# A change to a kernel

A Trainium2 kernel in raw Bass. Each change is traced through the code before it is run; then its result is given, and at the end why.

## The inputs

From the reference program:

~~~python
D_MODEL = 1024
BATCH = 1
SEQ = 256
DEPTH = 1
GRID_W = 64
CTX_LEN = 256
ATTN_WIDTH = 512
N_HEADS = 8
N_KV_HEADS = 2
HEAD_DIM = ATTN_WIDTH // N_HEADS
KV_REP = N_HEADS // N_KV_HEADS
KV_WIDTH = N_KV_HEADS * HEAD_DIM
CONV_WIDTH = D_MODEL - ATTN_WIDTH
CONV_HEADS = 8
CONV_K = 3
MIX_WIDTH = ATTN_WIDTH + CONV_WIDTH
IN_COLS = ATTN_WIDTH + 2 * KV_WIDTH + 3 * CONV_WIDTH
ROPE_THETA = 10000.0
ROPE_AXIS_DIM = HEAD_DIM // 2
ROPE_FREQS = ROPE_AXIS_DIM // 2
Q_BLOCK = 128
N_GROUPS = 4
EXPERTS_PER_GROUP = 8
N_EXPERTS = N_GROUPS * EXPERTS_PER_GROUP
TOP_K = 2
D_EXPERT = 768
MOE_BLOCK = 128
N_MOD = 6
EPS = 1e-6
N_META = 16
CHUNK = 128
PAD = CHUNK - N_META
RET_HEADS = 4
RET_DK = D_MODEL // RET_HEADS
RET_DV = 2 * RET_DK
SB_HEADS = D_MODEL // 64
SB_DH = 64
D_FF = -(-8 * D_MODEL // (3 * 256)) * 256
ROPE_BASE = 10000.0
NORM_EPS = 1e-6
GN_EPS = 1e-5
PROJ_WIDTH = sum(PROJ_SPLIT)
_drawn_inputs = setup_inputs
def setup_inputs(seed=0):
    out = dict(first_inputs(seed))
    for name, value in second_inputs(seed + 1).items():
        if name != "x":
            out[name + "_2"] = value
    return out
def setup_inputs(seed=0):
    import zlib
    import numpy as np
    out = dict(_drawn_inputs(seed))
    spreads = {}
    factors = {'norm1_g': 3.33,
     'q_norm_g': 8.0,
     'k_norm_g': 6.264,
     'attn_out_g': 4.248,
     'conv_out_g': 7.474,
     'norm2_g': 3.214,
     'norm_mix_post_2': 3.342,
     'norm_ffn_pre_2': 3.456,
     'norm_ffn_post_2': 4.617}
    for name, (base, spread) in spreads.items():
        noise = np.random.default_rng([zlib.crc32(name.encode()), seed]).standard_normal(out[name].shape)
        drawn = base * np.exp(spread * noise) if base else spread * noise
        out[name] = __import__('jax').numpy.asarray(drawn.astype(out[name].dtype))
    for name, factor in factors.items():
        out[name] = (out[name] * factor).astype(out[name].dtype)
    return out
~~~

## The kernel

This version passes the check below. Parts that the changes do not touch are left out, as marked.

~~~python
from contextlib import ExitStack
import concourse.bass as bass
import numpy as np
from concourse import mybir
F32 = mybir.dt.float32
I32 = mybir.dt.int32
U32 = mybir.dt.uint32
ALU = mybir.AluOpType
ACT = mybir.ActivationFunctionType
AX = mybir.AxisListType.X
P = 128
D = 1024
KD = D // P
TOK = 256
TT = TOK // P
HEADS, HD, KVH = 8, 64, 2
CV = 4
E, EG, FE = 32, 4, 768
JE = FE // P
CAP = 32
SWEEPS = TOK // CAP
EPS, GN_EPS = 1e-6, 1e-5
BIG = 1e30
SLOT = KD * FE
PAIRS = E // 2
META = 16
LK = META + TOK
RH, RDV, RDK = 4, 512, 256
# ... lines 29 to 31 left out
CW = 512
CSLOT = KD * CW
CSLOTS = 3
DIAG = 3 * P
CA = dict(ident=(0, P), ones=(128, P), before=(256, P), headmean=(384, P), iota=(512, E), iota4p8=(544, EG),
          iota4=(548, EG), steps7=(552, 7), rope_cos=(568, 64), rope_sin=(632, 64), fold=(696, EG + E))
CA_N = 696 + EG + E
# ... lines 39 to 44 left out
NR = 64
RSLOT = KD * 512
N_PAIRS = TT * HEADS // 2
FIRST_STEP, N_UNITS = 11, 38
FO_ROUNDS, FO_TAIL = 4, 16
N_STEPS = SH // 2
def build(nc, A, out):
    ctx = ExitStack()
    with ctx:
        def sem(name):
            return ctx.enter_context(nc.semaphore(name))
        mem = ctx.enter_context(nc.sbuf_tensor("mem", [P, 53000], F32))
        PS = ctx.enter_context(nc.psum_tensor("PS", [P, 8, 512], F32))
        top_idx = ctx.enter_context(nc.sbuf_tensor("top_idx", [P, TT, 8], U32))
        extra_i = ctx.enter_context(nc.sbuf_tensor("extra_i", [P, 1], I32))
# ... lines 60 to 63 left out
            def take(self, *dims):
                n = 1
                for d in dims:
                    n *= d
                o = self.at
                self.at += n
                assert self.at <= self.end, (self.at, self.end)
                return shaped(mem[:, o:o + n], *dims)
        def shaped(ap, *dims):
            if len(dims) == 2:
                return ap.rearrange("p (a b) -> p a b", a=dims[0])
            if len(dims) == 3:
                return ap.rearrange("p (a b c) -> p a b c", a=dims[0], b=dims[1])
            return ap
        def flat(ap):
            return ap.rearrange("p a b -> p (a b)")
        slots = mem[:, 0:6 * SLOT].rearrange("p (s n) -> p s n", s=6)
        keep = Region(6 * SLOT, 53000 - 6 * SLOT)
        consts = keep.take(CA_N)
        K = {n: consts[:, o:o + w] for n, (o, w) in CA.items()}
        ident = K["ident"]
        xrow = keep.take(TT, D)
        vecT = keep.take(VEC_N)
        V = {n: vecT[:, o:o + w] for n, (o, w) in VEC.items()}
        small = keep.take(752)
        at_h2 = keep.at
        probs = keep.take(2, 2, 512)
        gate2 = keep.take(256)
        metaT = keep.take(KD, META)
        diag = keep.take(2, 2, P)
        at_rows = keep.at
        w_kv = keep.take(KD, 256)
        gate1 = keep.take(D)
        mixT = keep.take(KD, TOK)
        at_bias = keep.at
        bias = keep.take(8, P)
        condT = keep.take(KD, 32)
        w_route = keep.take(KD, NR)
        keep.take(256)
        at_expert = keep.at
        xTe = keep.take(2, KD, CAP)
        hTe = keep.take(2, JE, CAP)
# ... lines 106 to 114 stand in the diff
        negmax, psums, precip, mx = sm.take(16), sm.take(16), sm.take(16), sm.take(16)
        hss, hrs = sm.take(20), sm.take(20)
        b_scale, lbias, scT, shT = sm.take(8), sm.take(EG + E), sm.take(8), sm.take(8)
        mhalf, eps_col, gneps = sm.take(1), sm.take(1), sm.take(1)
        bn, mv = sm.take(TT, 6), sm.take(TT, 2)
        logits = sm.take(TT, EG + E)
        gmax, gsum, ed, den = sm.take(TT), sm.take(TT), sm.take(TT), sm.take(TT)
        gexp, gsel = sm.take(TT, EG), sm.take(TT)
        goh, gcand = sm.take(TT, EG), sm.take(TT, EG)
        emask = sm.take(TT, E)
        top8 = sm.take(TT, 8)
        top_e, wts = sm.take(TT, 2), sm.take(TT, 2)
        f_eps, hn_scale = sm.take(TT), sm.take(TT)
        maxc, hit7, extra_f = sm.take(1), sm.take(7), sm.take(1)
        ring = [mem[:, RSLOT * s:RSLOT * s + RSLOT] for s in range(4)] + [None, mem[:, 5 * SLOT:5 * SLOT + RSLOT]]
        temp = Region(4 * RSLOT, 3 * SLOT - 4 * RSLOT)
        qk_sq, rope_tmp, modA = temp.take(640), temp.take(768), temp.take(CW)
        slot3 = Region(3 * SLOT, SLOT)
# ... lines 133 to 136 left out
        slot4 = Region(4 * SLOT, SLOT)
        hT = slot4.take(KD, 512)
        wo_conv = shaped(flat(hT), CV, D)
        xn = slot4.take(2, D)
        qT, kT, vrow = shaped(flat(xn)[:, 0:1024], 4, TOK), flat(xn)[:, 1024:1536], shaped(flat(xn)[:, 1536:2048], 4, P)
        slot5 = Region(5 * SLOT, SLOT)
        wo_att = slot5.take(4, D)
        ctxrow = shaped(flat(wo_att)[:, 0:2 * D], TT, D)
        pT = slot5.take(2, 2, 4 * P)
        junk = flat(probs.rearrange("p a b c -> p (a b) c"))[:, 0:D]
# ... lines 147 to 168 left out
        merged = qR
        vbuf = tail.take(2, TT, RDV)
        vmbuf = tail.take(2, RDV)
        vS, vmS = shaped(vbuf.rearrange("p a b c -> p (a b c)"), TT, D), flat(vmbuf)
        yr = tail.take(2, TT, RDV)
        ysbT = shaped(mem[:, at_expert:at_expert + KD * TOK], KD, TOK)
        gates = tail.take(2 * KD, TOK)
        hnrow = tail.take(2, D)
        gsig = flat(hnrow)
        rot_tmp = flat(hnrow)[:, 0:4 * LK]
        gn_tmp = flat(hnrow)[:, 0:TT * RDV]
        sT = tail.take(RH, DIAG)
        sTm = tail.take(RH, TOK)
        EL = shaped(shared[:, 0:6 * DIAG], 6, DIAG)
        aT = shaped(shared[:, 6 * DIAG:12 * DIAG], 6, DIAG)
        hnT = shaped(mem[:, at_h2:at_h2 + KD * LK], KD, LK)
        rest = Region(at_h2 + KD * LK, at_rows - at_h2 - KD * LK)
        Lm, aTm = rest.take(TOK), rest.take(2, TOK)
        late = Region(at_rows, 3 * D + KD * TOK)
# ... lines 188 to 190 left out
        lateb = Region(at_bias, 8 * P + KD * 32 + KD * NR + 256)
        ff_tmp = lateb.take(2, 2 * TOK)
        final_g = flat(ff_tmp)
        ffnpost = lateb.take(D)
        S = {}
        for n in ("ld_consts ld_x ld_ctx ld_c ld_vec ld_rows cleared set_cond cond_ready "
                  "rstd_done xn_ready xnT_psum xnT_evac vec_psum mod_psum modA_evac modT_psum mods_ready hTc_ready hTx_ready "
                  "ld_vec2 vec2_psum vec2_ready qkv_psum qkv_evac gbgc_psum gbgc_evac u_psum u_evac "
                  "modB_rows modB_out ld_gate2 ld_rowmods qksq_done qksq_sum qk_rstd qk_ready qkT_psum qkT_ready "
# ... lines 200 to 207 stand in the diff
                  "mz_psum splm_done Lm_ready z_psum spl_done L_ready cum_psum m_psum arg_done argm_done aT_ready aTm_ready "
                  "vals_psum ysb_evac gates_sig ro_psum so_psum merge_done mix_psum mixsq_done mix_rstd h_ready ff_psum ff_silu ff_ready "
                  "fo_psum fosq_done fo_rstd out_ready out_done").split():
            S[n] = sem(n)
        w_full = [sem(f"w_full{i}") for i in range(6)]
# ... lines 213 to 219 left out
        columns = {W_KV: (512, 256), W_Q: (0, 512), W_GB: (768, 512), W_GC: (1280, 512), W_U: (1792, 512)}
        freed = {W_Q: ("qkv_psum", 6), W_GB: ("gbgc_psum", 4), W_GC: ("gbgc_psum", 8), W_U: ("u_psum", 4)}
        freed_mod = {W_A: 1, W_B: 5}
        landed, used, slot_of, before_it = {}, [0] * 6, {}, {}
        for n, (kind, i, s) in enumerate(order):
# ... lines 225 to 227 left out
            used[s] += 1
            landed[kind, i] = 16 * used[s]
        used[4] += 1
        used[5] += 2
        w_gate = A["w_gate"].rearrange("e (p c) f -> p e c f", c=KD)
        w_up = A["w_up"].rearrange("e (p c) f -> p e c f", c=KD)
        w_down = A["w_down"].rearrange("e (p j) d -> p e j d", j=JE)
        def chunk(kind, i=0):
            if kind == W_KV:
                return w_kv
# ... lines 238 to 241 left out
        def chunk_landed(eng, kind, i=0):
            eng.wait_ge(w_full[slot_of[kind, i]], landed[kind, i])
# ... lines 244 to 257 left out
        for name, i, first, value in (("sq", 0, 12, 4), ("sk", 0, 14, 8), ("sv", 0, 16, 11), ("sq", 1, 12, 15), ("sk", 1, 14, 19),
                                      ("sv", 1, 16, 22), ("ga", 0, 18, 26), ("ga", 1, 18, 30), ("gb", 0, 20, 34), ("gb", 1, 20, 38)):
# ... lines 260 to 284 left out
        def chunk2_landed(eng, name, i):
            n = C2[name, i]
            before = [len(seconds[m][1]) == 3 for m in range(n % CSLOTS, n + 1, CSLOTS)]
            eng.wait_ge(c_full[n % CSLOTS], 16 * (len(before) + sum(before)))
# ... lines 289 to 300 left out
        def _(sp):
            for kind, i, s in order:
                prior = before_it[kind, i]
                if prior is not None:
                    name, value = ("mod_psum", freed_mod[prior[0]] + prior[1]) if prior[0] in freed_mod else freed[prior[0]]
                    sp.wait_ge(S[name], value)
                if kind == W_A:
                    sp.dma_start(chunk(kind, i), w_mod[:, 2 * i:2 * i + 2, 0:2 * D]).then_inc(w_full[s], 16)
                elif kind == W_B:
                    sp.dma_start(chunk(kind, i), w_mod[:, i, 2 * D:6 * D]).then_inc(w_full[s], 16)
                else:
                    if kind == W_Q:
                        sp.wait_ge(S["xn_ready"], 2)
                    first, width = columns[kind]
                    sp.dma_start(chunk(kind, i), w_in[:, :, first:first + width]).then_inc(w_full[s], 16)
            sp.wait_ge(S["u_psum"], CV)
            sp.dma_start(wo_conv, w_out[:, CV:2 * CV, :]).then_inc(w_full[4], 16)
            sp.wait_ge(S["mod_psum"], 11)
            heads = A["w_out"][0:512, :].rearrange("(g j d) n -> g d j n", g=2, j=4)
            for gg in range(2):
                sp.dma_start(wo_att[64 * gg:64 * gg + 64], heads[gg]).then_inc(w_full[5], 16)
            def load(s, e):
# ... lines 323 to 344 stand in the diff
            with sp.If(extra > 0):
                with sp.Fori(0, extra) as r:
                    with sp.Fori(0, PAIRS) as it:
                        load_pair(it, r * PAIRS + it + (PAIRS - 1))
            sp.wait_ge(S["ye_psum"], extra * E + (E - 1))
            for n, (src, dims, _, _) in enumerate(seconds):
                if n >= CSLOTS:
                    sp.wait_ge(S[seconds[n - CSLOTS][2]], seconds[n - CSLOTS][3])
# ... lines 353 to 355 left out
                dst = shaped(cslots[:, n % CSLOTS, 0:size], *dims)
                parts = [(dst[:, :, u], src[:, :, u]) for u in range(2)] if len(dims) == 3 else [(dst, src)]
                for to, of in parts:
                    sp.dma_start(to, of).then_inc(c_full[n % CSLOTS], 16)
            sp.wait_ge(S["out_ready"], 1)
            sp.dma_start(out[0:P, :], xrow[:, 0, :]).then_inc(S["out_done"], 16)
            sp.wait_ge(S["out_ready"], 2)
            sp.dma_start(out[P:2 * P, 0:CW], xrow[:, 1, 0:CW]).then_inc(S["out_done"], 16)
            sp.wait_ge(S["out_done"], 48)
        @block.gpsimd
        def _(g):
            g.memset(flat(condT), 0.0).then_inc(S["set_cond"], 1)
            g.memset(eps_col, EPS).then_inc(S["set_cond"], 1)
            g.memset(mhalf, -0.5)
            for name, (o, n) in VEC.items():
                src, dst = A[name], vec[o:o + n, :]
                if name == "conv_w":
                    src = src.rearrange("k (a p) -> (k a) p", p=P)
                elif name == "attn_out_g":
                    src, dst = src.rearrange("o (g j d) -> (o j) g d", g=2, j=4), dst.rearrange("j (g d) -> j g d", g=2)
                elif name == "b_mod":
                    src = src[:, 0:2 * D].rearrange("o (a p) -> (o a) p", p=P)
                else:
                    src = src.rearrange("o (a p) -> (o a) p", p=P)
                g.dma_start(dst, src).then_inc(S["ld_vec"], 16)
            g.dma_start(metarow, A["meta_tokens_2"]).then_inc(S["ld_vec"], 16)
            g.dma_start(headg[:, 0:64], A["q_norm_g"].to_broadcast([P, HD])).then_inc(S["ld_vec"], 16)
            g.dma_start(headg[:, 64:128], A["k_norm_g"].to_broadcast([P, HD])).then_inc(S["ld_vec"], 16)
            g.wait_ge(S["cleared"], 2)
# ... lines 385 to 387 left out
            g.dma_start(w_route[:, :, 0:EG], A["w_group"].rearrange("(c p) n -> p c n", p=P)).then_inc(S["ld_rows"], 16)
            g.dma_start(w_route[:, :, EG:EG + E], A["w_router"].rearrange("(c p) n -> p c n", p=P)).then_inc(S["ld_rows"], 16)
            g.dma_start(norm2_pc, A["norm2_g"].rearrange("o (p c) -> (o p) c", c=KD)).then_inc(S["ld_rows"], 16)
            def power(dst, src, n, scale, eps=EPS):
                g.tensor_scalar(dst, src, scale, eps, ALU.mult, ALU.add)
                g.drain()
                return g.tensor_tensor(dst, dst, mhalf.to_broadcast([P, n]), ALU.pow)
            for t in range(4):
                g.wait_ge(S["qksq_sum"], t + 1)
                n = 2 if t < 2 else 10
                power(hrs[:, 0:n], hss[:, 0:n], n, 1.0 / HD).then_inc(S["qk_rstd"], 1)
# ... lines 399 to 403 left out
            g.dma_start(gate1, mod_d[0:1, 0:D].to_broadcast([P, D])).then_inc(S["ld_rowmods"], 16)
            for i, a in enumerate((1, 2)):
                g.dma_start(vec2[8 * i:8 * i + 8, :], mod_d[0, a * D:(a + 1) * D].rearrange("(a p) -> a p", p=P)).then_inc(S["ld_vec2"], 16)
            for dst, i in ((shift_pc, 1), (scale_pc, 2)):
                g.dma_start(dst, mod_d[0, i * D:(i + 1) * D].rearrange("(p c) -> p c", c=KD)).then_inc(S["ld_rowmods"], 16)
# ... lines 409 to 418 stand in the diff
                g.drain()
                g.tensor_tensor(hn_scale[:, t:t + 1], hn_scale[:, t:t + 1], mhalf, ALU.pow).then_inc(S["n_rstd"], 1)
            for t in range(TT):
                power(rstd[:, 6 + t:7 + t], sumsq[:, 6 + t:7 + t], 1, 1.0 / D).then_inc(S["f_rstd"], 1)
            g.memset(vmS, 0.0).then_inc(S["vm_zero"], 1)
            for n in range(RH):
                g.wait_ge(S["y_var"], n + 1)
                g.tensor_scalar(mv[:, :, 1], mv[:, :, 1], 1.0, GN_EPS, ALU.mult, ALU.add)
                g.drain()
                g.tensor_tensor(mv[:, :, 1], mv[:, :, 1], mhalf.to_broadcast([P, TT]), ALU.pow).then_inc(S["y_rstd"], 1)
            def power_of_halves(dst, halves, done, value):
                g.wait_ge(S[done], value)
                g.tensor_scalar(dst, sumsq[:, halves[0]:halves[0] + 1], 1.0 / D, EPS, ALU.mult, ALU.add)
                g.drain()
                g.wait_ge(S[done], value + 1)
                g.tensor_scalar(dst, sumsq[:, halves[1]:halves[1] + 1], 1.0 / D, dst, ALU.mult, ALU.add)
                g.drain()
                return g.tensor_tensor(dst, dst, mhalf, ALU.pow)
            g.wait_ge(S["mixsq_done"], 1)
            power(rstd[:, 11:12], sumsq[:, 11:12], 1, 1.0 / D).then_inc(S["mix_rstd"], 1)
            g.wait_ge(S["nsq_done"], 1)
            power(rstd[:, 8:9], sumsq[:, 8:9], 1, 1.0 / D).then_inc(S["n_rstd"], 1)
            power_of_halves(rstd[:, 12:13], (12, 15), "mixsq_done", 2).then_inc(S["mix_rstd"], 1)
            g.wait_ge(S["nsq_done"], 2)
            power(rstd[:, 9:10], sumsq[:, 9:10], 1, 1.0 / D).then_inc(S["n_rstd"], 1)
            g.wait_ge(S["fosq_done"], 1)
            power(rstd[:, 13:14], sumsq[:, 13:14], 1, 1.0 / D).then_inc(S["fo_rstd"], 1)
            power_of_halves(rstd[:, 14:15], (14, 15), "fosq_done", 2).then_inc(S["fo_rstd"], 1)
        @block.scalar
        def _(a):
# ... lines 449 to 451 left out
            a.dma_start(consts, A["consts_a"]).then_inc(S["ld_consts"], 16)
            a.dma_start(xrow, A["x"].rearrange("b (t p) d -> p (b t) d", p=P)).then_inc(S["ld_x"], 16)
# ... lines 454 to 465 left out
            for i in range(4):
                a.wait_ge(S["ld_ctx" if i < 2 else "ld_x"], 16)
                src = ctxrow[:, i, :] if i < 2 else xrow[:, i - 2, :]
                a.activation(junk, src, ACT.Square, accum_out=sumsq[:, i:i + 1])
                inv_root(rstd[:, i:i + 1], sumsq[:, i:i + 1], P, 1.0 / D).then_inc(S["rstd_done"], 1)
# ... lines 471 to 479 left out
            inv_root(rstd[0:META, 8:9], sumsq[0:META, 8:9], META, 1.0 / D).then_inc(S["m_rstd"], 1)
# ... lines 481 to 486 left out
            def head_sumsq(t):
# ... lines 488 to 491 left out
                a.activation(qk_sq[:, o:640], qk[:, t, o:640], ACT.Square).then_inc(S["qksq_done"], 1)
# ... lines 493 to 508 left out
            a.activation(sqT, yT, ACT.Square).then_inc(S["convsq_done"], 1)
            a.wait_ge(S["convms_psum"], 1)
            inv_root(flat(sqT), flat(PS[:, 6:8, :]), P, 1.0).then_inc(S["convsd_done"], 1)
            def softmax_rows(p):
# ... lines 513 to 515 left out
                for gg in range(2):
                    j = 2 * p + gg
                    a.activation(probs[:, p % 2, gg, :], PS[:, s_bank(p) + gg, :], ACT.Exp, bias=negmax[:, j:j + 1],
                                 scale=HD ** -0.5, accum_out=psums[:, j:j + 1]).then_inc(S["p_ready"], 1)
            def head_square(t):
# ... lines 521 to 523 left out
                a.activation(sqA[:, t, :], PS[:, 6 + t, :], ACT.Square).then_inc(S["asq_done"], 1)
# ... lines 525 to 537 left out
            for t in range(TT):
                a.wait_ge(S["x_half"], 2 * t + 2)
                a.activation(junk2, xrow[:, t, :], ACT.Square, accum_out=sumsq[:, 4 + t:5 + t])
                inv_root(rstd[:, 4 + t:5 + t], sumsq[:, 4 + t:5 + t], P, 1.0 / D).then_inc(S["x_rstd"], 1)
            a.wait_ge(S["lgT_psum"], 1)
            a.activation(lgT, PS[:, 6, 0:TOK + 1], ACT.Copy).then_inc(S["lgT_ready"], 1)
            a.wait_ge(S["gexp_in"], 1)
            a.activation(gexp, gexp, ACT.Exp).then_inc(S["gexp_out"], 1)
            a.wait_ge(S["eexp_in"], 1)
            a.activation(ed, ed, ACT.Exp).then_inc(S["eexp_out"], 1)
            a.preload_act_table_set("silu_and_others")
# ... lines 549 to 555 stand in the diff
                    expert(it, h)
            a.wait_ge(S["route_ready"], 1)
            extra = a.value_load(extra_i[0:1, 0:1], min_val=0, max_val=SWEEPS - 1)
            with a.If(extra > 0):
                with a.Fori(0, extra) as r:
# ... lines 561 to 575 stand in the diff
            a.preload_act_table_set("natural_log_exp_and_others")
            def unit_out(u):
                a.wait_ge(S["unit_psum"], u + 1)
                src = PS[:, unit_bank(u), :]
                m = u % 4 if u < 8 else 4 + (u - FIRST_STEP) % 4
                if u < 4 or FIRST_STEP <= u < FIRST_STEP + 4:
                    last = a.activation(qR[:, m, :], src[:, 0:TOK], ACT.Copy, scale=HD ** -0.5)
                else:
                    last = a.activation(kR[:, m, :], src[:, 0:LK], ACT.Copy)
                last.then_inc(S[f"unit_evac{u % 2}"], 1)
            def softplus_tail(dst, src):
                a.activation(dst, src, ACT.Abs)
# ... lines 588 to 596 left out
            for s in range(N_STEPS):
                G, first = s // 2, FIRST_STEP + 3 * s
# ... lines 599 to 644 left out
            def whole_square(src, col, done):
                a.drain()
                a.activation(flat(sT)[:, 0:D], src, ACT.Square, accum_out=sumsq[:, col:col + 1]).then_inc(S[done], 1)
            def half_squares(psum, value, cols, done):
                for o in range(2):
                    a.wait_ge(S[psum], value + o)
                    a.drain()
                    a.activation(flat(sT)[:, 0:CW], PS[:, 6 + o, :], ACT.Square,
                                 accum_out=sumsq[:, cols[o]:cols[o] + 1]).then_inc(S[done], 1)
# ... lines 654 to 656 left out
            whole_square(xrow[:, 0, :], 8, "nsq_done")
            half_squares("mix_psum", 3, (12, 15), "mixsq_done")
            a.wait_ge(S["h_ready"], 2)
            whole_square(xrow[:, 1, :], 9, "nsq_done")
# ... lines 661 to 666 left out
            whole_square(flat(PS[:, 4:6, :]), 13, "fosq_done")
            half_squares("fo_psum", FO_ROUNDS + 3, (14, 15), "fosq_done")
            a.wait_ge(S["out_ready"], 3)
            a.dma_start(out[P:2 * P, CW:D], xrow[:, 1, CW:D]).then_inc(S["out_done"], 16)
        @block.vector
        def _(v):
# ... lines 673 to 680 stand in the diff
                src = ctxrow[:, i, :] if i < 2 else xrow[:, i - 2, :]
                v.wait_ge(S["rstd_done"], i + 1)
                if i >= 2:
                    v.wait_ge(S["xnT_psum"], 2 * (i - 1))
                v.tensor_scalar(xn[:, i % 2, :], src, rstd[:, i:i + 1], None, ALU.mult).then_inc(S["xn_ready"], 1)
            v.wait_ge(S["vec_psum"], 1)
            v.tensor_copy(vecT, PS[:, 0, 0:VEC_N])
            v.drain()
            v.tensor_scalar(b_scale, V["b_mod"][:, 8:16], 1.0, None, ALU.add)
            v.wait_ge(S["m_rstd"], 1)
            v.tensor_scalar(metahn, metarow, rstd[0:META, 8:9], None, ALU.mult).then_inc(S["mhn_ready"], 1)
            v.wait_ge(S["mT_psum"], 1)
            v.tensor_tensor(metaT, shaped(PS[:, 3, 0:KD * META], KD, META), wide(V["norm_mix_pre_2"], KD, META), ALU.mult)
            v.wait_ge(S["modT_psum"], 1)
            columns_of = PS[:, 2, :].rearrange("p (n g w) -> p n g w", n=4, g=4)
            for r in range(2):
                v.tensor_tensor(shaped(mods[:, r, 0:8], 2, 4), columns_of[:, 2:4, :, r], shaped(b_scale, 2, 4), ALU.add)
                v.tensor_tensor(shaped(mods[:, r, 8:16], 2, 4), columns_of[:, 0:2, :, r], shaped(V["b_mod"][:, 0:8], 2, 4), ALU.add)
# ... lines 699 to 703 left out
            for c in range(KD):
                v.tensor_scalar(hT[:, c, 0:TOK], hT[:, c, 0:TOK], mods[:, 1, c:c + 1], mods[:, 1, 8 + c:9 + c],
                                ALU.mult, ALU.add).then_inc(S["hTc_ready"], 1)
            v.wait_ge(S["ld_vec"], 16 * (len(VEC) + 3))
            for t in range(4):
                lo, n = (8, 2) if t < 2 else (0, 10)
                rows = shaped(qk[:, t, 64 * lo:640], n, HD)
                v.wait_ge(S["qksq_done"], t + 1)
                v.reduce_sum(hss[:, 0:n], shaped(qk_sq[:, 64 * lo:640], n, HD), AX).then_inc(S["qksq_sum"], 1)
# ... lines 713 to 756 left out
            for half in range(2):
                v.tensor_tensor(modB[:, 4 * half:4 * half + 4, :], shaped(PS[:, half, :], 4, P), bias[:, 4 * half:4 * half + 4, :],
                                ALU.add).then_inc(S["modB_rows"], 1)
# ... lines 760 to 764 left out
            def row_max(p):
                two = slice(2 * p, 2 * p + 2)
# ... lines 767 to 769 left out
                v.tensor_scalar(negmax[:, two], mx[:, two], -HD ** -0.5, None, ALU.mult).then_inc(S["negmax_ready"], 1)
# ... lines 771 to 797 left out
            v.wait_ge(S["vec2_psum"], 1)
            v.tensor_copy(shT, PS[:, 0, 0:8])
            v.scalar_tensor_tensor(scT, PS[:, 0, 8:16], 1.0, V["norm2_g"], ALU.add, ALU.mult).then_inc(S["vec2_ready"], 1)
            def x_half(n):
# ... lines 802 to 806 left out
                v.tensor_tensor(xrow[:, t, part], xrow[:, t, part], xo_tmp[:, o, :], ALU.add).then_inc(S["x_half"], 1)
# ... lines 808 to 830 left out
            v.tensor_tensor(gexp, lg, wide(gmax, TT, EG), ALU.subtract).then_inc(S["gexp_in"], 1)
# ... lines 832 to 859 left out
            v.tensor_tensor(chosen, onehot[:, :, 0, :], onehot[:, :, 1, :], ALU.add).then_inc(S["onehot_ready"], 1)
# ... lines 861 to 887 left out
            def picks(e, h):
# ... lines 889 to 894 left out
                last.then_inc(S["pick_ready"], 1)
            def expert(it, n, h):
                v.wait_ge(S["xe_psum"], n * 2 + (h + 1))
                v.transpose(xTe[:, h], PS[:, 2 * h, 0:256].rearrange("p (q j) -> p j q", j=KD))
                v.drain()
                v.tensor_tensor(xTe[:, h], xTe[:, h], wide(scale_pc, KD, CAP), ALU.mult)
                v.drain()
                v.tensor_tensor(xTe[:, h], xTe[:, h], wide(shift_pc, KD, CAP), ALU.add).then_inc(S["xe_ready"], 1)
                v.wait_ge(S["silu_ready"], n * 2 + (h + 1))
                v.tensor_tensor(hmid, silu_g, PS[:, 2 * h + 1, 192:384], ALU.mult)
                v.drain()
                v.transpose(hTe[:, h], hmid.rearrange("p (q j) -> p j q", j=JE)).then_inc(S["he_ready"], 1)
                v.wait_ge(S["ye_psum"], n * 2 + (h + 1))
                v.tensor_tensor(yexp[:, h, :], PS[:, 2 * h, 0:256], gate2, ALU.mult).then_inc(S["y_ready"], 1)
                picks(it * 2 + (h + 2), h)
            picks(0, 0)
            picks(1, 1)
            v.tensor_tensor(counts[:, 0:E], counts[:, 0:E], counts[:, E:2 * E], ALU.add)
            v.drain()
            v.reduce_max(maxc, counts[:, 0:E], AX)
            v.drain()
            v.tensor_tensor(hit7, maxc.to_broadcast([P, 7]), K["steps7"], ALU.is_gt)
# ... lines 917 to 922 left out
            with v.Fori(0, PAIRS) as it:
                for h in range(2):
                    expert(it, it, h)
            extra = v.value_load(extra_i[0:1, 0:1], min_val=0, max_val=SWEEPS - 1)
            with v.If(extra > 0):
                with v.Fori(0, extra) as r:
                    v.drain()
                    v.tensor_scalar(iota_r, iota_r, float(CAP), None, ALU.add)
                    v.drain()
                    for h in range(2):
                        picks(h, h)
                    with v.Fori(0, PAIRS) as it:
                        for h in range(2):
                            expert(it, r * PAIRS + it + PAIRS, h)
# ... lines 937 to 955 stand in the diff
                last = normed_T(1 + n, P, gain[:, 4 * h:4 * h + 4],
                                hnT[:, 4 * h:4 * h + 4, META + P * t:META + P * t + P], n, 4, P)
            last.then_inc(S["hnT_ready"], 1)
            for t in range(TT):
                v.wait_ge(S["f_rstd"], t + 1)
                v.tensor_scalar(xrow[:, t, :], hnrow[:, t, :], rstd[:, 6 + t:7 + t], None, ALU.mult)
            def unit_out(u):
                v.wait_ge(S["unit_psum"], u + 1)
                src = PS[:, unit_bank(u), :]
                k = u - 8 if u < FIRST_STEP else u - 19
                if u >= 22:
                    last = v.tensor_copy(gates[:, u - 22, :], src[:, 0:TOK])
                elif k < 2:
                    i = 0 if u < FIRST_STEP else 1
                    last = v.tensor_copy(vS[:, k, CW * i:CW * i + CW], src)
                else:
                    i = 0 if u < FIRST_STEP else 1
                    v.wait_ge(S["vm_zero"], 1)
                    for gg in range(4):
                        own = slice(32 * gg, 32 * gg + META)
                        heads = vmS[own, CW * i:CW * i + CW].rearrange("p (j g d) -> p j g d", j=2, g=4)[:, :, gg, :]
                        last = v.tensor_copy(heads, shaped(src[own, 0:P], 2, HD))
                last.then_inc(S[f"unit_evac{u % 2}"], 1)
            v.wait_ge(S["ld_consts2"], 16)
            for u in range(8, FIRST_STEP):
                unit_out(u)
            for s in range(N_STEPS):
                G, first = s // 2, FIRST_STEP + 3 * s
                if s % 2 == 0:
                    v.wait_ge(S["splm_done"], G + 1)
                    v.scalar_tensor_tensor(Lm, PS[:, 4, 0:TOK], 0.0, Lm, ALU.max, ALU.add).then_inc(S["Lm_ready"], 1)
# ... lines 987 to 1000 left out
                v.scalar_tensor_tensor(pairs_of(aT, s), z_banks(s), 0.0, K2["invalid"].unsqueeze(1).to_broadcast([P, 2, DIAG]),
                                       ALU.min, ALU.add).then_inc(S["arg_done"], 1)
# ... lines 1003 to 1011 left out
            for n in range(2 * RH):
# ... lines 1013 to 1025 left out
                v.tensor_tensor(dst[:, 2 * h + 1, 0:w], tmp[2], tmp[3], ALU.add).then_inc(S["rot_done"], 1)
# ... lines 1027 to 1053 left out
            for j in range(4):
# ... lines 1055 to 1058 left out
                v.tensor_tensor(dst, dst, tmp, ALU.add).then_inc(S["merge_done"], 1)
# ... lines 1060 to 1064 left out
            def joined(t, col, part, done):
                v.scalar_tensor_tensor(xrow[:, t, part], hnrow[:, t, part], rstd[:, col + t:col + t + 1], xrow[:, t, part],
                                       ALU.mult, ALU.add).then_inc(S[done], 1)
            gain = V["norm_ffn_pre_2"]
            def ffn_normed(t):
                v.drain()
                v.wait_ge(S["n_rstd"], 3 + t)
                v.tensor_scalar(hnrow[:, t, :], xrow[:, t, :], rstd[:, 8 + t:9 + t], None, ALU.mult).then_inc(S["hn_ready"], 1)
# ... lines 1073 to 1078 left out
            v.wait_ge(S["ld_posts"], 32)
# ... lines 1080 to 1105 left out
        def _(pe):
# ... lines 1107 to 1111 left out
            def transposes(bank, srcs, rows=P):
                for i, s in enumerate(srcs):
                    last = pe.transpose(PS[:, bank, rows * i:rows * i + rows], s, ident[0:rows, 0:rows])
                return last
# ... lines 1116 to 1145 left out
            pe.transpose(PS[:, 0, 0:VEC_N], vec, ident[0:VEC_N, 0:VEC_N]).then_inc(S["vec_psum"], 1)
# ... lines 1147 to 1252 left out
            pe.wait_ge(w_full[4], 16 * used[4])
# ... lines 1254 to 1262 left out
            pe.transpose(PS[:, 0, 0:16], vec2, ident[0:16, 0:16]).then_inc(S["vec2_psum"], 1)
            pe.wait_ge(w_full[5], 16 * used[5])
            def x_T(n):
                t, o = n // 2, n % 2
                pe.wait_ge(S["x_half"], n + 1)
                transposes((6, 7, 0, 1)[n], [xrow[:, t, P * c:P * c + P] for c in range(4 * o, 4 * o + 4)]).then_inc(S["xT_psum"], 1)
# ... lines 1269 to 1275 left out
            def route_part(t, o):
                pe.wait_ge(S["xT_ready"], 2 * t + o + 1)
                for i in (2 * o, 2 * o + 1):
                    for k in range(2):
                        last = mm(PS[64 * k:64 * k + 64, 6, P * t:P * t + P], w_route[:, 2 * i + k, :], xT[:, 2 * i + k, P * t:P * t + P],
                                  start=i == 0, stop=i == KD // 2 - 1, skip_group_check=True)
# ... lines 1282 to 1285 left out
            route_part(0, 1)
            x_T(3)
            for i in range(KD // 2):
                for k in range(2):
                    mm(PS[64 * k:64 * k + 64, 6, TOK:TOK + 1], w_route[:, 2 * i + k, :], shT[:, 2 * i + k:2 * i + k + 1],
# ... lines 1291 to 1298 stand in the diff
                last = mm(PS[:, 7, NR * t:NR * t + EG + E], rows, K["fold"], start=True, stop=True, skip_group_check=True)
            last.then_inc(S["logit_psum"], 1)
            pe.wait_ge(S["onehot_ready"], 1)
# ... lines 1302 to 1310 stand in the diff
                last.then_inc(S["back_psum"], 1)
                for t in range(TT):
                    for gg in range(4):
                        last = mm(PS[32 * gg:32 * gg + 32, 2 * h, 0:256], pick[:, h, t, :], xrow[:, t, 256 * gg:256 * gg + 256],
                                  start=t == 0, stop=t == TT - 1, skip_group_check=True)
                last.then_inc(S["xe_psum"], 1)
# ... lines 1317 to 1329 stand in the diff
                    for gg in range(4):
                        o = D * j + 256 * gg
                        last = mm(PS[32 * gg:32 * gg + 32, 2 * h, 0:256], hTe[:, h, j, :],
                                  slots[:, 3 * h + 2, o:o + 256], start=j == 0, stop=j == JE - 1, skip_group_check=True)
                last.then_inc(S["ye_psum"], 1)
                pe.wait_ge(S["y_ready"], n * 2 + (h + 1))
# ... lines 1336 to 1345 stand in the diff
            extra = pe.value_load(extra_i[0:1, 0:1], min_val=0, max_val=SWEEPS - 1)
            with pe.If(extra > 0):
                with pe.Fori(0, extra) as r:
                    with pe.Fori(0, PAIRS) as it:
                        for h in range(2):
                            expert(r * PAIRS + it + PAIRS, h, r * (E + 2) + it * 2 + (E + 2 + h + 1))
# ... lines 1352 to 1359 stand in the diff
                    last = mm(PS[:, bank, off:off + n], w[:, c, col:col + P], rhs(c), start=c == 0, stop=c == KD - 1,
                              skip_group_check=True)
                return last
            def x_of(c):
                return hnT[:, c, META:LK]
            def all_of(c):
                return hnT[:, c, :]
            def unit(u):
# ... lines 1368 to 1384 left out
                elif k < 10:
                    chunk2_landed(pe, "sv", i)
                    lo = META + P * (k - 8)
                    last = rows_of(b, chunk2("sv", i), lambda c: hnT[:, c, lo:lo + P], CW)
# ... lines 1389 to 1454 left out
            for s in range(N_STEPS):
                G, first = s // 2, FIRST_STEP + 3 * s
# ... lines 1457 to 1574 left out
            def ffn_T(t):
                pe.wait_ge(S["hn_ready"], 3 + t)
                for h in range(2):
                    transposes(2 * t + h, [hnrow[:, t, P * c:P * c + P] for c in range(4 * h, 4 * h + 4)]).then_inc(S["hnT_psum"], 1)
# ... lines 1579 to 1663 left out
        for gg in range(4):
# ... lines 1665 to 1691 left out
~~~

## The check

Each version is built for the chip and then run in the instruction-level simulator with its race detector on. The run must end, and the outputs must be finite and agree with the reference within bounds. A version can fail by a data race, a semaphore race, a deadlock, NaN or inf, wrong values, a read of memory that it has not written, or a refusal by the build. The simulator fills memory that was never written with NaN and refuses most reads of bytes that still belong to an earlier tile.

## Change 1, to the kernel above

~~~diff
--- before.py
+++ after.py
@@ -106,9 +106,12 @@
         silu_g, hmid = keep.take(192), keep.take(192)
         yexp = keep.take(2, 256)
         pick = keep.take(2, TT, CAP)
-        pickw, back = shaped(flat(w_kv)[:, 0:2 * TT * P], 2, TT, P), shaped(flat(w_kv)[:, 1024:1024 + 2 * TOK], 2, TOK)
+        free = flat(probs.rearrange("p a b c -> p (a b) c"))
+        pickw, back = shaped(free[:, 0:2 * TT * P], 2, TT, P), shaped(free[:, 1024:1024 + 2 * TOK], 2, TOK)
+        up_first = mem[:, at_rows:at_rows + SLOT]
+        assert at_rows + SLOT <= at_bias + 8 * P
         posadj, wdense = keep.take(TT, E + 2), keep.take(TT, E + 2)
-        iota_r, zeros = keep.take(P), keep.take(P)
+        iota_r = keep.take(P)
         scale_pc, shift_pc, norm2_pc = keep.take(KD), keep.take(KD), keep.take(KD)
         sm = Region(6 * SLOT + CA_N + TT * D + VEC_N, 752)
         sumsq, rstd = sm.take(16), sm.take(16)
@@ -200,8 +203,8 @@
                   "conv_ready convsq_done convms_psum convsd_done conv_done s_psum negmax_ready p_ready diag_ready pT_psum "
                   "pT_evac0 pT_evac1 pv_psum asq_done ams_psum a_rstd mixT_ready xoc_psum xo_psum x_half x_rstd "
                   "xT_psum xT_ready lgT_psum lgT_ready logit_psum gexp_in gexp_out eexp_in eexp_out onehot_ready rank_psum route_ready "
-                  "pick_ready xe_psum xe_ready gu_psum silu_ready he_ready ye_psum "
-                  "back_psum back_ready y_ready comb_psum ld_final x1_pre q_ready fsq_done f_rstd ld_consts2 ld_posts "
+                  "pick_ready x1sq_done w_first xe_psum xe_ready gu_psum silu_ready he_ready ye_psum "
+                  "back_psum back_ready y_ready comb_psum ld_final q_ready fsq_done f_rstd ld_consts2 ld_posts "
                   "m_rstd mhn_ready mT_psum "
                   "nsq_done n_rstd hn_ready hnT_psum hnT_ready rqk_psum rot_done rs_psum rs_ready v_psum v_evac rg_psum rg_silu "
                   "y_psum y_var y_rstd yr_ready yrT_psum yrT_evac unit_psum unit_evac0 unit_evac1 vm_zero "
@@ -323,22 +326,31 @@
                 w = (w_gate, w_up, w_down)[s % 3]
                 dst = slots[:, s, :].rearrange("p (o c f) -> p o c f", o=1, f=w.shape[-1])
                 sp.dma_start(dst, w[:, bass.ds(e, 1)]).then_inc(w_full[s], 16)
-            def load_pair(it, before):
+            def load_pair(it, before, first=False):
                 for h in range(2):
                     for s in range(3 * h, 3 * h + 3):
-                        sp.wait_ge(S["gu_psum"] if s % 3 < 2 else S["ye_psum"], before * 2 + (h + 1))
+                        if first and s == 1:
+                            continue
+                        if s % 3 < 2:
+                            sp.wait_ge(S["gu_psum"], before * 4 + (2 * h + s % 3 + 1))
+                        else:
+                            sp.wait_ge(S["ye_psum"], before * 2 + (h + 1))
                         load(s, it * 2 + h)
             sp.wait_ge(S["mod_psum"], 12)
             for s in range(3):
-                load(s, 0)
+                load(s, 2 if s == 1 else 0)
             sp.wait_ge(S["conv_ready"], 1)
             sp.wait_ge(S["modB_out"], 64)
             load(3, 1)
             sp.wait_ge(S["xoc_psum"], 4)
             load(4, 1)
+            sp.wait_ge(S["x_half"], 4)
+            sp.wait_ge(S["vec2_psum"], 1)
+            sp.dma_start(up_first.rearrange("p (c f) -> p c f", f=FE), w_up[:, 0]).then_inc(S["w_first"], 16)
             sp.wait_ge(S["logit_psum"], 1)
             load(5, 1)
-            with sp.Fori(0, PAIRS - 1) as it:
+            load_pair(1, 0, first=True)
+            with sp.Fori(1, PAIRS - 1) as it:
                 load_pair(it + 1, it)
             sp.wait_ge(S["route_ready"], 1)
             extra = sp.value_load(extra_i[0:1, 0:1], min_val=0, max_val=SWEEPS - 1)
@@ -409,10 +421,11 @@
             for gg in range(4):
                 o = 3 * D + 256 * gg
                 g.dma_start(gate2[32 * gg:32 * gg + 32], mod_d[0:1, o:o + 256].to_broadcast([32, 256])).then_inc(S["ld_gate2"], 16)
-            g.wait_ge(S["vec2_psum"], 1)
+            g.wait_ge(S["gu_psum"], 2)
             g.dma_start(final_g, A["final_g"].to_broadcast([P, D])).then_inc(S["ld_final"], 16)
             for t in range(TT):
-                g.wait_ge(S["fsq_done"], 2 * t + 2)
+                g.wait_ge(S["x1sq_done"], 2 - t)
+                g.wait_ge(S["fsq_done"], t + 1)
                 g.tensor_scalar(f_eps[:, t:t + 1], sumsq[:, 6 + t:7 + t], EPS / D, EPS * EPS, ALU.mult, ALU.add)
                 g.drain()
                 g.tensor_scalar(hn_scale[:, t:t + 1], sumsq[:, 9 + t:10 + t], 1.0 / D, f_eps[:, t:t + 1], ALU.mult, ALU.add)
@@ -549,7 +562,7 @@
             def expert(n, h):
                 a.wait_ge(S["back_psum"], n * 2 + (h + 1))
                 a.activation(back[:, h, :], PS[:, 2 * h + 1, 0:TOK], ACT.Copy).then_inc(S["back_ready"], 1)
-                a.wait_ge(S["gu_psum"], n * 2 + (h + 1))
+                a.wait_ge(S["gu_psum"], n * 4 + (2 * h + 2))
                 a.activation(silu_g, PS[:, 2 * h + 1, 0:192], ACT.Silu).then_inc(S["silu_ready"], 1)
             with a.Fori(0, PAIRS) as it:
                 for h in range(2):
@@ -561,15 +574,18 @@
                     with a.Fori(0, PAIRS) as it:
                         for h in range(2):
                             expert(r * PAIRS + it + PAIRS, h)
-            for t in range(TT):
-                a.wait_ge(S["x1_pre"], t + 1)
-                a.activation(flat(sT)[:, 0:D], xrow[:, t, :], ACT.Square,
-                             accum_out=sumsq[:, 6 + t:7 + t]).then_inc(S["fsq_done"], 1)
+            def moe_square(t, whole, done):
                 a.drain()
-                a.wait_ge(S["q_ready"], t + 1)
-                a.activation(flat(sT)[:, 0:D], hnrow[:, t, :], ACT.Square,
-                             accum_out=sumsq[:, 9 + t:10 + t]).then_inc(S["fsq_done"], 1)
-                a.drain()
+                src = flat(PS[:, 4 + 2 * t:6 + 2 * t, :]) if whole else hnrow[:, t, :]
+                col = (6 if whole else 9) + t
+                a.activation(flat(sT)[:, 0:D], src, ACT.Square, accum_out=sumsq[:, col:col + 1]).then_inc(S[done], 1)
+            a.wait_ge(S["comb_psum"], extra * E + E)
+            moe_square(1, True, "x1sq_done")
+            a.wait_ge(S["q_ready"], 1)
+            moe_square(0, False, "fsq_done")
+            moe_square(0, True, "x1sq_done")
+            a.wait_ge(S["q_ready"], 2)
+            moe_square(1, False, "fsq_done")
             a.dma_start(consts2, A["consts_c"]).then_inc(S["ld_consts2"], 16)
             a.dma_start(mixpost, A["norm_mix_post_2"].to_broadcast([P, D])).then_inc(S["ld_posts"], 16)
             a.dma_start(ffnpost, A["norm_ffn_post_2"].to_broadcast([P, D])).then_inc(S["ld_posts"], 16)
@@ -673,8 +689,7 @@
             def wide(ap, *shape):
                 return ap.unsqueeze(len(ap.shape)).to_broadcast([P, *shape])
             v.memset(flat(bias), 0.0).then_inc(S["cleared"], 1)
-            v.memset(w_route[:, :, EG + E:NR], 0.0)
-            v.memset(zeros, 0.0).then_inc(S["cleared"], 1)
+            v.memset(w_route[:, :, EG + E:NR], 0.0).then_inc(S["cleared"], 1)
             v.memset(vTc[:, :, 0:1], 0.0)
             v.memset(vTc[:, :, TOK + 1:TOK + 2], 0.0)
             for i in range(4):
@@ -937,19 +952,17 @@
             v.wait_ge(S["ld_final"], 16)
             v.wait_ge(S["comb_psum"], extra * E + E)
             for t in range(TT):
-                v.tensor_tensor(shaped(xrow[:, t, :], 4, 256), shaped(xrow[:, t, :], 4, 256), PS[:, 4:8, 256 * t:256 * t + 256],
-                                ALU.add).then_inc(S["x1_pre"], 1)
-                v.drain()
-                v.tensor_tensor(hnrow[:, t, :], xrow[:, t, :], final_g, ALU.mult).then_inc(S["q_ready"], 1)
+                if t == 1:
+                    v.wait_ge(S["x1sq_done"], 1)
+                v.tensor_tensor(hnrow[:, t, :], flat(PS[:, 4 + 2 * t:6 + 2 * t, :]), final_g, ALU.mult).then_inc(S["q_ready"], 1)
             def normed_T(n_psum, rows, gain, dst, bank, blocks, width):
                 v.wait_ge(S["hnT_psum"], n_psum)
                 return v.tensor_tensor(dst, shaped(PS[:, bank, 0:blocks * width], blocks, width),
                                        wide(gain, blocks, width), ALU.mult)
-            hn = shaped(flat(merged)[:, 0:2 * D], 2, D)
             v.tensor_copy(hnT[:, :, 0:META], metaT)
             for t in range(TT):
                 v.wait_ge(S["n_rstd"], 1 + t)
-                v.tensor_scalar(hn[:, t, :], hnrow[:, t, :], hn_scale[:, t:t + 1], None, ALU.mult).then_inc(S["hn_ready"], 1)
+                v.tensor_scalar(diag[:, 0, t, :], ident, hn_scale[:, t:t + 1], None, ALU.mult).then_inc(S["hn_ready"], 1)
             gain = V["norm_mix_pre_2"]
             for n in range(4):
                 t, h = n // 2, n % 2
@@ -1291,8 +1304,10 @@
                        start=i == 0, stop=i == KD // 2 - 1, skip_group_check=True)
             route_part(1, 0)
             route_part(1, 1).then_inc(S["lgT_psum"], 1)
-            for b in range(4, 6):
-                mm(PS[:, b, :], zeros, consts[:, 0:CW], start=True, stop=True)
+            def residual(t, o):
+                mm(PS[:, 4 + 2 * t + o, :], ident, xrow[:, t, CW * o:CW * o + CW], start=True, stop=True)
+            residual(0, 0)
+            residual(0, 1)
             pe.wait_ge(S["lgT_ready"], 1)
             for t in range(TT + 1):
                 rows = lgT[:, P * t:P * t + P] if t < TT else lgT[:, TOK:TOK + 1].to_broadcast([P, P])
@@ -1302,9 +1317,9 @@
             pe_chosen = chosen.rearrange("p t e -> p (t e)")
             mm(PS[:, 2, 0:2 * E], K["before"], pe_chosen, start=True, stop=True)
             mm(PS[:, 3, 0:2 * E], K["ones"], pe_chosen, start=True, stop=True).then_inc(S["rank_psum"], 1)
-            for b in range(6, 8):
-                mm(PS[:, b, :], zeros, consts[:, 0:CW], start=True, stop=True)
-            def expert(n, h, p):
+            residual(1, 0)
+            residual(1, 1)
+            def expert(n, h, p, first=False):
                 pe.wait_ge(S["pick_ready"], p)
                 for t in range(TT):
                     last = mm(PS[:, 2 * h + 1, P * t:P * t + P], pickw[:, h, t, :], ident, start=True, stop=True, skip_group_check=True)
@@ -1317,13 +1332,18 @@
                 pe.wait_ge(S["back_ready"], n * 2 + (h + 1))
                 pe.wait_ge(S["xe_ready"], n * 2 + (h + 1))
                 for j in range(2):
-                    pe.wait_ge(w_full[3 * h + j], n * 16 + (16 * used[3 * h + j] + 16))
-                for c in range(KD):
-                    for gg in range(4):
-                        o = FE * c + 192 * gg
-                        last = mm(PS[32 * gg:32 * gg + 32, 2 * h + 1, 0:384], xTe[:, h, c, :],
-                                  slots[:, 3 * h:3 * h + 2, o:o + 192], start=c == 0, stop=c == KD - 1, skip_group_check=True)
-                last.then_inc(S["gu_psum"], 1)
+                    s = 3 * h + j
+                    w = up_first if first and j == 1 else slots[:, s, :]
+                    if first and j == 1:
+                        pe.wait_ge(S["w_first"], 16)
+                    else:
+                        pe.wait_ge(w_full[s], n * 16 + (16 * used[s] + (0 if s == 1 else 16)))
+                    for c in range(KD):
+                        for gg in range(4):
+                            o = FE * c + 192 * gg
+                            last = mm(PS[32 * gg:32 * gg + 32, 2 * h + 1, 192 * j:192 * j + 192], xTe[:, h, c, :],
+                                      w[:, o:o + 192], start=c == 0 and j == 0, stop=c == KD - 1, skip_group_check=True)
+                    last.then_inc(S["gu_psum"], 1)
                 pe.wait_ge(S["he_ready"], n * 2 + (h + 1))
                 pe.wait_ge(w_full[3 * h + 2], n * 16 + (16 * used[3 * h + 2] + 16))
                 for j in range(JE):
@@ -1336,10 +1356,12 @@
                 for t in range(TT):
                     for gg in range(4):
                         own = slice(32 * gg, 32 * gg + 32)
-                        last = mm(PS[:, 4 + gg, 256 * t:256 * t + 256], back[own, h, P * t:P * t + P], yexp[own, h, :],
+                        last = mm(PS[:, 4 + 2 * t + gg // 2, 256 * (gg % 2):256 * (gg % 2) + 256], back[own, h, P * t:P * t + P], yexp[own, h, :],
                                   start=False, stop=True, skip_group_check=True)
                 last.then_inc(S["comb_psum"], 1)
-            with pe.Fori(0, PAIRS) as it:
+            for h in range(2):
+                expert(0, h, h + 1, first=h == 0)
+            with pe.Fori(1, PAIRS) as it:
                 for h in range(2):
                     expert(it, h, it * 2 + (h + 1))
             pe.wait_ge(S["route_ready"], 1)
@@ -1352,8 +1374,10 @@
             for n in range(4):
                 t, h = n // 2, n % 2
                 pe.wait_ge(S["hn_ready"], 1 + t)
-                hn = flat(merged)[:, D * t:D * t + D]
-                transposes(n, [hn[:, P * c:P * c + P] for c in range(4 * h, 4 * h + 4)]).then_inc(S["hnT_psum"], 1)
+                for c in range(4):
+                    last = mm(PS[:, n, P * c:P * c + P], hnrow[:, t, CW * h + P * c:CW * h + P * c + P], diag[:, 0, t, :],
+                              start=True, stop=True, skip_group_check=True)
+                last.then_inc(S["hnT_psum"], 1)
             pe.wait_ge(S["hnT_ready"], 1)
             def block_T(bank, w, col, rhs, n, off=0, start=True):
                 for c in range(KD):
~~~

### Trace

1. Hunks in order.
- `pickw`/`back` move from `w_kv` to `probs`; `up_first` is laid over `at_rows`; `zeros` goes.
- Names: `x1sq_done` and `w_first` added, `x1_pre` removed.
- SP: slot 1 first holds expert 2's up weights, `gu_psum` counts by 4 per pair, and `up_first` is loaded.
- GpSimd: `final_g` waits on `gu_psum`; new waits before `f_eps`.
- ScalarE: silu threshold; squares taken from banks 4-7.
- VectorE: `cleared`, `hnrow` read from PSUM, `diag` written.
- PE: `residual` replaces the zero matmuls; gate and up split; combine re-addressed; first pair peeled; scaled transposes through `diag`.

2. Space. `up_first` is 8*768 = 6144 words. From `at_rows`: w_kv 2048, gate1 1024, mixT 2048, bias 1024, so exactly 6144, and the assert holds with equality. condT and w_route lie beyond. `free` has 2048 words; pickw takes 0:512 and back 1024:1536. Dropping `zeros` only shrinks the layout.

3. Is the region under `up_first` free at the DMA? SP waits `x_half` >= 4, `vec2_psum` >= 1, and earlier `modB_out` >= 64. The fourth x_half follows the xo matmuls reading mixT and closes x_half's own work; its gate1 read is presumably in left-out lines. The bias adds precede modB_out. w_kv's matmuls precede the attention. Where `junk2`, `xT` and `xo_tmp` lie is defined in left-out lines. `load(5, 1)` waiting `logit_psum` is consistent with xT in slot 5, but does not establish it. This stays open without evidence of a fault.

4. Who overwrites `up_first` before its read? `final_g` is `ff_tmp`, 1024 words at `at_bias`, the last part of up_first. Its DMA now waits `gu_psum` >= 2, the up half of expert 0. That increment sits on the last matmul, and PE matmuls complete in order. GpSimd's visible later work is all post-MoE, so no cycle forms. The `late` DMAs (`mixpost` and others) follow ScalarE's `comb_psum` wait.

5. Slot counts. `gu_psum` gains two per expert. Pair 0 gives 1, 2 for h=0 and 3, 4 for h=1. SP waits `before * 4 + (2 * h + s % 3 + 1)`: slots 0, 1, 3, 4 give 1, 2, 3, 4, each its own reader. Silu waits 2 and 4, then 6 and 8 for n=1.

6. Slot 1's semaphore. Expert 2's load is its first after `used`. PE at n=0 waits `w_first` and skips slot 1; at n=1 it waits 16+16*used[1], exactly that load. SP's `load_pair(1, 0, first=True)` skips s=1. `Fori(1, PAIRS - 1)` gives it=1..14, loading pairs 2..15; pair 2's slot-1 load waits gu 6, after pair 1's read. At n=15 fifteen loads are needed and made. In an extra sweep, n=16 loads expert 0 as the sixteenth and waits 256+16*used[1]. Other slots keep +16. Only one newer load can be outstanding per slot, and only after the old wait passed.

7. Does the split accumulation lose bits? Per quadrant gg, j=0, c=0 starts, clearing the bank there, and writes columns 0:192. The gate sum accumulates through c=7. At j=1, c=0 has start False on columns 192:384: bits are clear, so it overwrites, then accumulates. `back` in this bank was evacuated before, by `back_ready`. The next gate start is in the other h's bank. Silu waits for both halves, and hmid follows silu_ready, so no bank has two engines on it.

8. Residual. PE has waited `x_half` 4 through x_T(3), so xrow is final. `residual(0, *)` fills banks 4 and 5 at the old location of the zero matmuls; `residual(1, *)` fills 6 and 7 after `onehot_ready`, again where zeros were written. All 512 columns × 128 partitions get their bits set. Combine uses start False at bank `4 + 2 * t + gg // 2`, column `256 * (gg % 2)`: gg=0..3 gives columns 0, 256, 512, 768 of token tile t. Row order matches `flat(PS[:, 4 + 2 * t:6 + 2 * t, :])`. An ident matmul gives x, so x plus MoE is in PSUM.

9. Do ScalarE and VectorE share a bank at the end? ScalarE first squares banks 6, 7 (x1sq=1) while VectorE multiplies 4, 5 (q=1). VectorE t=1 waits x1sq 1 before 6, 7. ScalarE touches hnrow 0 after q 1 (fsq=1), then banks 4, 5 (x1sq=2), then waits q 2 and squares hnrow 1 (fsq=2). The banks stay disjoint in time. There is no cycle: x1sq=1 needs only comb_psum.

10. GpSimd counts. t=0 waits x1sq >= 2 and fsq >= 1, the squares into columns 6 and 9. t=1 waits x1sq >= 1 and fsq >= 2: columns 7 and 10. Each increment is attached to its square. f_rstd's later reads are covered too.

11. hnT production. `diag[:, 0, t, :]` is ident scaled per partition by hn_scale. PE computes hnrow-block.T @ diag: feature rows, token columns, each token scaled. Blocks `CW * h + P * c` match 4h+c. hnrow's write reaches PE through q_ready, fsq_done, n_rstd and hn_ready. The diag occupies words 2432..2944 from at_h2; hnT ends at 2176, so the metaT copy and hnT writes miss it. aTm shares it later, after hnT_ready, hence after PE's reads.

12. hnT over probs. `v.tensor_copy(hnT[:, :, 0:META], metaT)` now overwrites pickw and back. PE's reads end with comb_psum. The two last picks (33 and 34, never consumed) write pickw on VectorE itself; the copy follows on the same strict-FIFO engine, past two multiplies. This is a write after write in queue order with no semaphore, and nothing reads the stale result; the per-op pipeline flush in the Trainium skill's VectorE page delays a next op, and only a read after write is warned about. It weighs lightly.

13. Earlier occupants of probs: softmax weights and `junk`. Their readers feed the routing chain, which precedes picks(0,0). No printed line puts routing scratch there.

14. Banks 4-7 after the MoE: PE's next visible writes there wait `hnT_ready`, downstream of n_rstd 2, which covers every square and both multiplies. `cleared` still reaches 2 with bias and w_route both complete. DMA issue on ScalarE still follows q_ready 2; its lost trailing drain exposes only an hnrow square into sT, and late is another region as printed.

15. Weighing. No printed line yields a certain fault; counts, banks, accumulation bits and algebra agree. The riskiest new access is the `up_first` DMA over w_kv/gate1/mixT/bias, guarded by `sp.wait_ge(S["x_half"], 4)` with `vec2_psum`; a hidden scratch alias such as junk2 there would be a race. Next is hnT over the unused last picks. The forecast is a pass, with a data race as the main alternative.

Verdict before the run: it passes the check (chance of passing: 73 in 100).

### Result

The version failed with a data race.

~~~text
PsumBankConflict: PSUM bank conflict (core 0): PE WRITE(PS) and the earlier PE WRITE(PS) both use PSUM bank 4, partitions 0-31, and nothing orders them: the earlier instruction is PE instruction #914 and engine PE is only synchronized with PE instructions through #913. PSUM collision: two Tensor Engine matmuls from different row tiles (stationary operands at SBUF partitions 0 and 32, tiling mode 32x128) write the same PSUM bank quadrant (partitions 0-127 and 0-127) without ordering. The PE array runs different row tiles of one tiling mode concurrently; on trn2 this is NRT error 1004 (PSUM_COLLISION) at 4 or more fp32 columns per matmul and silently wrong sums at 1-2 columns.
Prior Instruction I-3060 :  PE Matmult wait:S[y_ready]>=1 out=[dt.float32@PS_set+2048:[[4096, 128], [1, 256]]] in=[dt.float32@mem_set+51856:[[53000, 32], [1, 256]], dt.float32@mem_set+41488:[[53000, 32], [1, 128]]] start_tensor_calc=False stop_tensor_calc=True tile_size=(32, 128) tile_position=(0, 0) 
Current Instruction I-3061 :  PE Matmult out=[dt.float32@PS_set+2304:[[4096, 128], [1, 256]]] in=[dt.float32@mem_set+1747856:[[53000, 32], [1, 256]], dt.float32@mem_set+1737488:[[53000, 32], [1, 128]]] start_tensor_calc=False stop_tensor_calc=True tile_size=(32, 128) tile_position=(32, 0) 
~~~

## Trying a fix

Both instructions are combine matmuls of the first expert. I-3060 waits `y_ready` >= 1, reads partitions from 0 and writes PS word 2048, bank 4 column 0: gg=0, t=0. I-3061 reads `1747856 - 51856 = 32 * 53000` words on, so partition 32, and writes word 2304, bank 4 column 256: gg=1. The changed bank `4 + 2 * t + gg // 2` joins two row tiles in every bank; before, `4 + gg` gave each its own. Queue order does not separate row tiles. A repair can use the old banks, or a completion wait or an explicit drain between row tiles. The old banks would undo the split that ScalarE and VectorE use afterwards, so one wait between even and odd gg is chosen. A new semaphore is refused by the build, so `lgT_psum`, finished by then, carries the count.

~~~diff
--- before.py
+++ after.py
@@ -1354,9 +1354,13 @@
                 last.then_inc(S["ye_psum"], 1)
                 pe.wait_ge(S["y_ready"], n * 2 + (h + 1))
-                for t in range(TT):
-                    for gg in range(4):
-                        own = slice(32 * gg, 32 * gg + 32)
-                        last = mm(PS[:, 4 + 2 * t + gg // 2, 256 * (gg % 2):256 * (gg % 2) + 256], back[own, h, P * t:P * t + P], yexp[own, h, :],
-                                  start=False, stop=True, skip_group_check=True)
+                for odd in range(2):
+                    for t in range(TT):
+                        for gg in (odd, odd + 2):
+                            own = slice(32 * gg, 32 * gg + 32)
+                            last = mm(PS[:, 4 + 2 * t + gg // 2, 256 * odd:256 * odd + 256], back[own, h, P * t:P * t + P], yexp[own, h, :],
+                                      start=False, stop=True, skip_group_check=True)
+                    if odd == 0:
+                        last.then_inc(S["lgT_psum"], 1)
+                        pe.wait_ge(S["lgT_psum"], n * 2 + (h + 2))
                 last.then_inc(S["comb_psum"], 1)
             for h in range(2):
~~~

Each half sends one row tile to each of banks 4 to 7, and the wait completes gg 0 and 2 before gg 1 and 3. The next expert's `y_ready` wait covers a `ye_psum` matmul issued after this combine, ordering the step back to gg 0. `lgT_psum` holds 1 beforehand, so expert n, h waits `n * 2 + h + 2`; ScalarE's wait for 1 precedes `lgT_ready`, which PE awaited. Risks are a left-out use of `lgT_psum` and faults hidden so far in `up_first` or the tail. Chance of passing: 75 in 100.

The patched version failed with a data race.

~~~text
RaceCondition: Single-core race (core 0)
WRITE(mem) without proper synchronization with prior op WRITE(mem) which is DVE instruction #535, but this WRITE is only synchronized with DVE instructions through #532.
Prior Instruction I-1473 : DVE TensorScalarPtr out=[dt.float32@mem_set+40720:[[53000, 128], [1, 128]]] in=[dt.float32@mem_set+52632:[[53000, 128], [1, 128]], dt.float32@mem_set:R[DVE_tmp_1464][[53000, 128], [1, 1]], dt.float32@mem_set:R[DVE_tmp_1478][[53000, 128], [1, 1]]] op0=AluOpType.is_equal reverse0=False op1=AluOpType.mult reverse1=False apply_transpose=False is_tensor_scalar_addr=False is_scalar_tensor_tensor=False is_tensor_tensor_scan=False negate_second_output=False 
Current Instruction I-1630 : DVE TensorCopy out=[dt.float32@mem_set+40464:[[53000, 128], [272, 8], [1, 16]]] in=[dt.float32@mem_set+42768:[[53000, 128], [1, 128]]] 
~~~

### A second try, on top of the first

The run shows the first fault gone: no bank conflict is reported, and another fault that it hid now shows. I-1630 is `v.tensor_copy(hnT[:, :, 0:META], metaT)`, starting at word 40464 with rows 272 apart. I-1473 is a pick written to 40720, that is 256 words on: `pickw[:, 1, 0, :]`, words 256 to 383. Row 1 of the copy covers 272 to 287 and overlaps it. Change 1 moved `pickw` over `probs`, under `hnT`. The last `picks` has no consumer, so no other engine's wait orders it before the copy: `comb_psum` covers DVE only through #532, the write is #535, and the queue alone is not completion. Step 12 saw this pair but gave it little weight. The repair must complete DVE's earlier writes before the copy: `v.drain()` there.

~~~diff
--- before.py
+++ after.py
@@ -960,4 +960,5 @@
                 return v.tensor_tensor(dst, shaped(PS[:, bank, 0:blocks * width], blocks, width),
                                        wide(gain, blocks, width), ALU.mult)
+            v.drain()
             v.tensor_copy(hnT[:, :, 0:META], metaT)
             for t in range(TT):
~~~

The drain completes every earlier DVE write, the last picks into `pickw` included, before the first write into `hnT`; the later `hnT` writes follow the same drain. It adds no count, no space and no wait on another engine, so no deadlock can arise. The `hnrow` multiplies already ran without a report. What remains is the tail after this copy, unseen so far: the scaled `diag` matmuls, and buffers laid out in left-out lines. Chance of passing: 84 in 100.

The patched version passed the check.

The run confirms the order carried on `lgT_psum` together with the drain, and the counts hold; the patched version was not run on a chip. The body of `picks` lies in left-out lines, so the second try took the last picks as the earlier write from the address and the instruction numbers in the message. Both races are cured, and the residual and scaled transposes of the change stay. Given up is the overlap on PE between even and odd gg, once per expert, across all four banks. The drain also covers the last picks of an extra sweep.

## Why change 1 failed

The Trainium skill's PSUM page decides the first fault: different row tiles may not write one bank × quadrant at once, and the hardware does not arbitrate. A chip would be harmed, with error 1004 measured at 4 or more columns. The second fault goes by the race detector's rule: a VectorE write over an earlier VectorE write needs that one's completion, not queue order alone. The run does not show that a chip would leave wrong bytes there. Before, `4 + gg` gave each row tile its own bank, and `pickw` lay in `w_kv`, clear of `hnT`; the removed `v.drain()` would have ordered the last picks as well.

The trace in hindsight. Step 8 went wrong. It checked the changed address only for row order and written bits, and never took up the operands `back[own, h, P * t:P * t + P], yexp[own, h, :]`, whose start partitions 0, 32, 64 and 96 make four row tiles. The removed line's `4 + gg` showed the old separation.

Step 9 asked about bank sharing only between ScalarE and VectorE. The in-order matmul completion that step 4 uses rightly does not help here, because different row tiles can still be writing at the same time. Step 15's "banks ... agree" therefore had no check of PE against PE behind it, and its "No printed line yields a certain fault" is false, since the combine lines are printed.

Step 12 found the second fault and let it go as one that "weighs lightly". That nothing reads the picks is the reason that `comb_psum` does not cover them. The two multiplies bring no drain, and the waits around them, on `comb_psum` and on `x1sq_done`, do not cover the last picks. The removed `v.drain()` stood before the `hnrow` multiply and was the line to miss. The `up_first` race that step 15 ranked first is not what either run reported, and the patched version passes with that load unchanged.

To carry over. When a change re-addresses PSUM outputs of matmuls whose operands are slices of 32 or 64 partitions, list the (row tile, bank) pair of every matmul in the loop. Two different row tiles of one tiling mode in one bank and quadrant need a wait or an explicit drain between them, even on the one PE queue and at disjoint columns. When an SBUF buffer moves under another, a last write that nobody reads still needs a drain or a wait before the overlapping write.
